# A change to a kernel

A Trainium2 kernel in raw Bass. Each change is traced through the code before it is run; then its result is given, and at the end why.

## The inputs

From the reference program:

~~~python
D_MODEL = 1024
BATCH = 1
SEQ = 512
DEPTH = 1
FOURIER_GROUPS = 4
FOURIER_WIDTH = D_MODEL // 2
FOURIER_GROUP_DIM = FOURIER_WIDTH // FOURIER_GROUPS
MLA_HEADS = 8
QK_NOPE_DIM = 64
QK_ROPE_DIM = 32
V_HEAD_DIM = (D_MODEL // 2) // MLA_HEADS
Q_LORA_RANK = 384
KV_LORA_RANK = 256
Q_BLOCK = 128
ROPE_THETA = 10000.0
D_FF = 2816
NORM_EPS = 1e-6
N_ADA = 9
W_IN_COLS = FOURIER_WIDTH + Q_LORA_RANK + KV_LORA_RANK + QK_ROPE_DIM + 2 * D_MODEL
SPLIT_1 = FOURIER_WIDTH
SPLIT_2 = SPLIT_1 + Q_LORA_RANK
SPLIT_3 = SPLIT_2 + KV_LORA_RANK
SPLIT_4 = SPLIT_3 + QK_ROPE_DIM
HEAD_DIM = 64
NSA_HEADS = 8
NSA_KV = 2
DSA_HEADS = 8
IDX_HEADS = 4
IDX_DIM = 64
CMP_LEN = 32
CMP_STRIDE = 16
CMP_HIDDEN = 2 * HEAD_DIM
SLC_LEN = 64
SLC_TOPN = 16
WIN = 512
DSA_TOPK = 256
D_FF_2 = 4 * D_MODEL
D_MIX = (NSA_HEADS + DSA_HEADS) * HEAD_DIM
EPS = 1e-6
SLC_Q_BLOCK = 16
NEG = -1e30
NSA_COLS = [NSA_HEADS * HEAD_DIM] + [NSA_KV * HEAD_DIM] * 6 + [NSA_HEADS * 3]
D_IN = sum(IN_COLS)
def setup_inputs(seed=0):
    out = dict(first_inputs(seed))
    for name, value in second_inputs(seed + 1).items():
        if name != "x":
            out[name + "_2"] = value
    return out
def setup_inputs(seed=0):
    import zlib
    import numpy as np
    out = dict(_drawn_inputs(seed))
    spreads = {}
    factors = {'ada_b': 4.127,
     'ffn1_norm': 8.0,
     'mix_norm': 8.0,
     'q_norm': 8.0,
     'w_q_up': 8.0,
     'kv_norm': 8.0,
     'w_kv_up': 4.817,
     'w_mla_out': 4.517,
     'ffn2_norm': 8.0,
     'b_ada_2': 3.469,
     'g_pre_mix_2': 4.467,
     'g_post_mix_2': 8.0,
     'g_pre_ffn_2': 8.0,
     'g_post_ffn_2': 8.0,
     'cmp_pe_k_2': 8.0,
     'cmp_pe_v_2': 56.514,
     'cmp_w1_k_2': 3.105,
     'cmp_w2_k_2': 3.165}
    for name, (base, spread) in spreads.items():
        noise = np.random.default_rng([zlib.crc32(name.encode()), seed]).standard_normal(out[name].shape)
        drawn = base * np.exp(spread * noise) if base else spread * noise
        out[name] = __import__('jax').numpy.asarray(drawn.astype(out[name].dtype))
    for name, factor in factors.items():
        out[name] = (out[name] * factor).astype(out[name].dtype)
    return out
~~~

## The kernel

This version passes the check below. Parts that the changes do not touch are left out, as marked.

~~~python
from contextlib import ExitStack
import numpy as np
import concourse.bass as bass
from concourse import mybir
F32 = mybir.dt.float32
F32R = mybir.dt.float32r
I32 = mybir.dt.int32
ALU = mybir.AluOpType
ACT = mybir.ActivationFunctionType
AX = mybir.AxisListType.X
P = 128
D = 1024
T = 512
NC = D // P
NQ = T // P
# ... lines 16 to 20 left out
NSA_HEADS, NSA_KV, HD = 8, 2, 64
IDX_HEADS = 4
CMP_LEN, CMP_STRIDE = 32, 16
N_CMP = (T - CMP_LEN) // CMP_STRIDE + 1
TOPK = min(256, T // 4)
NEG = -1e30
TAKEN = -3e38
EPS = 1e-6
START = 3
SLOT = 2048
# ... lines 31 to 35 left out
I2 = dict(qn=0, kc=512, vc=640, ks=768, vs=896, kw=1024, vw=1152, gl=1280, qd=1304, kd=1816, vd=1880,
# ... lines 37 to 43 left out
W_FO = W_DFT_S + 2
W_QUP = W_FO + 2
W_KVUP = W_QUP + 2
W_GATE = W_KVUP + 1
W_MLA = W_GATE + 8
# ... lines 49 to 56 stand in the diff
ADA_STEPS = ADA_1 + 6 * D // 256
ADA_STEPS_1 = 38
START_STEPS = (0, 4, 1, 5, 2, 6, 3, 7)
ADA_START = len(START_STEPS)
ROWS = ADA_START // 2
K_ID, K_R64, K_R96, K_CAUSAL, K_CADD, K_CMUL, K_FREQ = 0, 128, 256, 352, 864, 992, 1120
K_COLS = 1122
V_FFN1, V_MIX, V_FFN2, V_FINAL, V_QN, V_KVN, V_ADA1 = 0, 8, 16, 24, 32, 35, 37
V_ADA2, V_PREMIX, V_POSTMIX, V_PREFFN, V_POSTFFN = 128, 176, 184, 192, 200
V_PE = 256
# ... lines 67 to 80 left out
    for qc in range(NQ):
# ... lines 82 to 95 left out
def build(nc, a, out):
# ... lines 97 to 99 left out
    def place(name, shape, dt=F32, at=None):
        n = 4 * int(np.prod(shape[1:]))
        if at is None:
            at = used[0]
            used[0] += -(-n // 32) * 32
        return nc.alloc_sbuf_tensor_at(name, shape, dt, offset=at)
    def sem(name):
        return ctx.enter_context(nc.semaphore(name))
    raw = place("raw", [P, 2, SLOT])
    w_hi = place("w_hi", [P, 2, SLOT], F32R)
    w_lo = place("w_lo", [P, 2, SLOT], F32R)
    xT = place("xT", [P, NC, T])
    h_hi = place("h_hi", [P, NC, T], F32R)
    h_lo = place("h_lo", [P, NC, T], F32R)
    tt = place("tt", [P, 2, T])
# ... lines 115 to 119 left out
    kst = place("kst", [P, K_COLS])
    vec = place("vec", [P, 320])
# ... lines 122 to 128 left out
    def at(kb):
        assert arena + kb * KB <= end, kb
        return int(arena + kb * KB)
# ... lines 132 to 161 left out
    qn = place("qn", [P, 4, T], at=at(0))
    ks = place("ks", [P, T], at=at(8))
    kw = place("kw", [P, T], at=at(12))
    qd = place("qd", [P, 4, T], at=at(16))
    kd = place("kd", [P, T], at=at(24))
    v2 = place("v2", [P, NQ, 320], at=at(26))
    score = place("score", [P, 1152], at=at(31))
    ptc = place("ptc", [P, NSA_KV, T], at=at(36))
# ... lines 170 to 186 stand in the diff
    vc = place("vc", [P, T + CMP_STRIDE], at=at(78.0625))
    qi = place("qi", [P, 2, T], at=at(80.125))
    ki = place("ki", [P, T], at=at(84.125))
    relu = place("relu", [P, 2, T], at=at(86.125))
# ... lines 191 to 197 left out
    ps = ctx.enter_context(nc.psum_tensor("ps", [P, 8, 512], F32))
    B_ADA, B_NORM, B_NORM2 = 4, 5, 6
    id_in, row_summed, row_ready = sem("id_in"), sem("row_summed"), sem("row_ready")
    c_in = sem("c_in")
    start_in = [sem(f"start_in{q}") for q in range(ADA_START)]
    raw_in = [sem("raw_in0"), sem("raw_in1")]
    hi_done = sem("hi_done")
    split_done = sem("split_done")
    tile_used = sem("tile_used")
    x_in = [sem(f"x_in{j}") for j in range(4)]
    kst_in, vec_in, pos_in, w2_in = sem("kst_in"), sem("vec_in"), sem("pos_in"), sem("w2_in")
    set_up = sem("set_up")
    x_tr, vec_tr, vec_ready, c_ready = sem("x_tr"), sem("vec_tr"), sem("vec_ready"), sem("c_ready")
    ada_in = [sem("ada_in0"), sem("ada_in1")]
    ada_summed, ada_mm, mod_read = sem("ada_summed"), sem("ada_mm"), sem("mod_read")
    dve_step = sem("dve_step")
    x_ready, y_ready = sem("x_ready"), sem("y_ready")
    n_sq, n_acc, n_sum, n_std, n_rb = (sem(f"norm_{s}") for s in ("sq", "acc", "sum", "std", "rb"))
    l_sq, l_acc, l_sum, l_std, l_rb = (sem(f"lat_{s}") for s in ("sq", "acc", "sum", "std", "rb"))
    h_t, h_hi_done, h_lo_done = sem("h_t"), sem("h_hi_done"), sem("h_lo_done")
    l_t, l_hi_done, l_lo_done = sem("l_t"), sem("l_hi_done"), sem("l_lo_done")
    ffn = [{s: sem(f"ffn{i}_{s}") for s in ("silu", "hid")} for i in (1, 2)]
    f3 = {s: sem(f"ffn3_{s}") for s in ("relu", "sq", "hid")}
    win_mm, win_hi, win_free = sem("win_mm"), sem("win_hi"), sem("win_free")
    ang, sin_done = sem("ang"), sem("sin_done")
    rp_mm, rp_raw, rp_rot, rp_out = sem("rp_mm"), sem("rp_raw"), sem("rp_rot"), sem("rp_out")
    kv_mm, kv_ev, kr_copied = sem("kv_mm"), sem("kv_ev"), sem("kr_copied")
    at_s, at_nm, at_exp, at_tr, at_ev, at_pv, at_o, at_sum, at_pt = (sem(f"at_{s}") for s in ("s", "nm", "exp", "tr", "ev", "pv", "o", "sum", "pt"))
    o_hi_done, o_lo_done = sem("o_hi_done"), sem("o_lo_done")
    gate_mm, gate_done, yb_mm, yb_read, yb_sum, yb_hi, yb_lo = (
        sem(s) for s in ("gate_mm", "gate_done", "yb_mm", "yb_read", "yb_sum", "yb_hi", "yb_lo"))
    wo_mm = sem("wo_mm")
    nat_mm, nat_sig, nat_ev = sem("nat_mm"), sem("nat_sig"), sem("nat_ev")
# ... lines 231 to 237 stand in the diff
    wo2_mm = sem("wo2_mm")
    ident = kst[:, K_ID:K_ID + P]
    DIRECT = (4, 6)
    ON_DVE = NC - 2
# ... lines 242 to 248 left out
    def w2d(w):
        return w.rearrange("o (k p) m -> p (o k) m", p=P)
    def tile_plan():
        t = {}
        w_in, w_in2 = w2d(a["w_in"]), w2d(a["w_in_2"])
        def whole(src):
            return [(src, 0, src.shape[2], 0)], src.shape[1], src.shape[2]
        for j, (c0, n) in enumerate(((IN_Q, 256), (IN_Q + 256, 256), (IN_KV + P, P + ROPE_1), (0, 256), (256, 256))):
# ... lines 257 to 266 left out
        for j in range(4):
            t[W_OUT + j] = whole(w2d(a["w_out"])[:, :, 256 * j:256 * j + 256])
            t[W_OUT2 + j] = whole(w2d(a["w_out_2"])[:, :, 256 * j:256 * j + 256])
        def parts(*names):
            loads, c = [], 0
            for name, n in names:
                first = I2[name] if isinstance(name, str) else I2[name[0]] + name[1]
                loads.append((w_in2[:, :, first:first + n], c, n, 0))
                c += n
            return loads, NC, c
        t[W_IN2] = parts(("qi", 256))
        t[W_IN2 + 1] = parts(("kd", HD), ("kd", HD), ("ki", HD), ("ki", HD))
        t[W_IN2 + 2] = parts(("vs", 128), ("vw", 128))
        t[W_IN2 + 3] = parts(("gl", 24), ("vd", 64), ("wi", 4))
        for j in range(2):
# ... lines 282 to 294 stand in the diff
    arrived = {}
    for n in range(N_TILES):
        loads_before[n % 2] += len(plan[n][0]) if n in plan else 1
        arrived[n] = 16 * loads_before[n % 2]
    def slot(t, n, kc, cols):
        return t[:, n % 2, 0:kc * cols].rearrange("p (k c) -> p k c", c=cols)
    def ffn_tiles(i):
        w = (W_FFN1, W_FFN2)[i]
        gate_w, up_w, down_w = (w2d(a[f"ffn{i + 1}_w_{s}"]) for s in ("gate", "up", "down"))
# ... lines 304 to 309 left out
    def signal(ins, s, i, per, tiles=1):
        ins.then_inc(tile_used, tiles) if i % per == per - 1 else ins.then_inc(s, 1)
    def wait_product(eng, s, i, per, n0, tiles=1, before=0):
        if i % per == per - 1:
            eng.wait_ge(tile_used, n0 + (i // per + 1) * tiles)
# ... lines 315 to 321 stand in the diff
        else:
            eng.wait_ge(rp_mm, 6 + sum(1 - last for _, last in ROT2[:i + 1]))
    @block.sync
    def _(sp):
        sp.dma_start(kst[:, 0:P], a["kst"][:, 0:P]).then_inc(id_in, 16)
        x_rows = a["x"].rearrange("o (c p) d -> p (o c) d", p=P)
        for j in range(4):
            c = slice(2 * P * j, 2 * P * j + 2 * P)
# ... lines 330 to 340 left out
        def load_tile(n):
            loads, kc, cols = plan[n]
            sp.wait_ge(split_done, n - 1)
            for src, c0, m, p0 in loads:
                sp.dma_start(slot(raw, n, kc, cols)[p0:p0 + src.shape[0], :, c0:c0 + m], src).then_inc(raw_in[n % 2], 16)
        def load_gu(n0, i, w, it0, u, first=False):
            if not first:
                sp.wait_ge(split_done, n0 + 2 * i + u - 1)
            src = w[:, :, bass.ds((i + it0) * 256, 256)]
            sp.dma_start(slot(raw, n0 + u, NC, 256), src).then_inc(raw_in[(n0 + u) % 2], 16)
# ... lines 351 to 354 left out
        for i in range(2):
            halves, gate_w, up_w, down_w = ffn_tiles(i)
            for half, (n0, it0, iters) in enumerate(halves):
# ... lines 358 to 381 left out
                kc = iters
# ... lines 383 to 399 left out
        for half in range(2):
            n0 = W_FFN3 + 16 * half
            with sp.Fori(0, 4) as it:
                for u in range(2):
                    sp.wait_ge(split_done, it * 2 + (n0 + u - 1))
                    src = up_w[:, :, bass.ds(it * 512 + (2048 * half + 256 * u), 256)]
# ... lines 406 to 415 left out
    def _(pool):
        def split(n, kc, cols, i=0, per=0, first=False, rows=P):
            size = kc * cols
            src, hi, lo = (t[0:rows, n % 2, 0:size] for t in (raw, w_hi, w_lo))
# ... lines 420 to 447 left out
        for half in range(2):
# ... lines 449 to 458 left out
    def half_of(t, h, c=None):
        r = HD * (h % 2)
        return t[r:r + HD] if c is None else t[r:r + HD, c]
# ... lines 462 to 485 left out
    ATT = [dict(units=mla_units(), t0=0, u0=0, c0=0, o=o_nat1, p=p1, small=small1),
           dict(units=block2_units(), t0=4 * MLA_HEADS, u0=MLA_HEADS, c0=4, o=o_nat2, p=p2, small=small2)]
    B_S, B_T, B_O, B_PAIR = (0, 1, 2), (3, 5), (6, 7), 4
# ... lines 489 to 496 left out
        return sum(x["last"] and x["h"] % 2 == 1 for x in units[:u + 1])
    @block.tensor
    def _(pe):
        def mm3(o, wh, wl, xh, xl, start, stop):
# ... lines 501 to 509 stand in the diff
        def pair_of_groups(banks, n, h_ready, first_done=None):
            wh, wl = slot(w_hi, n, NC, 256), slot(w_lo, n, NC, 256)
            for k in range(NC):
                pe.wait_ge(h_lo_done, h_ready + k + 1)
                for m in range(2):
                    c = slice(P * m, P * m + P)
                    last = mm3(ps[:, banks[m]], wh[:, k, c], wl[:, k, c], h_hi[:, k], h_lo[:, k], k == 0, k == NC - 1)
                    if first_done is not None and k == NC - 1 and m == 0:
# ... lines 518 to 566 left out
        def start_columns(pair):
            if pair:
                pe.wait_ge(mod_read, pair)
            for q, ready in ((0, row_ready), (1, ada_summed)):
                pe.wait_ge(ready, pair + 1)
                rows = slice(0, (1, P)[q])
# ... lines 573 to 577 left out
        def first_gates(pair):
            wh, wl = slot(w_hi, 0, NC, 256), slot(w_lo, 0, NC, 256)
# ... lines 580 to 596 left out
        def gate_up(i, half, it, tiles=(0, 1)):
# ... lines 598 to 609 left out
        def run_ffn(i):
            f = ffn[i]
            halves = ffn_tiles(i)[0]
            for half, (n0, it0, iters) in enumerate(halves):
# ... lines 614 to 616 left out
                first = i == 0 and half == 0
# ... lines 618 to 623 left out
                with pe.Fori(0, 2) as jj:
                    for jo in range(2):
                        pe.wait_ge(x_ready, jj * 4 + (x0 + 2 * jo - 2))
                        for u in range(2):
# ... lines 628 to 630 left out
                            for m in range(2):
                                last = group(ps[:, 2 * jo + m], n, iters, 256, P * m, P, g_hi, g_lo,
                                             k0=iters * u, start=u == 0, stop=u == 1)
# ... lines 634 to 662 left out
        for gr in range(4):
# ... lines 664 to 687 left out
        for j in range(2):
            n = W_FO + j
            pe.wait_ge(split_done, n + 1)
            wh, wl = slot(w_hi, n, 4, 512), slot(w_lo, n, 4, 512)
# ... lines 692 to 812 left out
        wh, wl = slot(w_hi, W_OUT, NC, 256), slot(w_lo, W_OUT, NC, 256)
        for k in range(NC):
            pe.wait_ge(yb_lo, k + 1)
            for i in range(2):
                c = slice(P * i, P * i + P)
                last = mm3(ps[:, i], wh[:, k, c], wl[:, k, c], h_hi[:, k], h_lo[:, k], k == 0, k == NC - 1)
                if k == NC - 1:
                    signal(last, wo_mm, i, 2)
        for i in range(2, 8):
# ... lines 822 to 825 left out
            signal(group(ps[:, i % 4], n, NC, 256, P * (i % 2), P, h_hi, h_lo), wo_mm, i, 2)
# ... lines 827 to 830 left out
        R64 = kst[:, K_R64:K_R64 + P]
        pend = [None]
        r = [0]
        def flush():
# ... lines 835 to 844 stand in the diff
        def next_tile(n):
            pe.wait_ge(split_done, n + 1)
        n = W_IN2
        next_tile(n)
        pe.wait_ge(rp_raw, 9)
        signal(pair_of_groups((1, 0), n, 24, rp_mm), rp_mm, 1, 2)
        rot(9, R64, P, rp_raw2)
        pend[0], r[0] = 1, 2
        n = W_IN2 + 1
        next_tile(n)
        for c in range(2):
            proj(n, c)
        flush()
        next_tile(W_IN2 + 3)
# ... lines 859 to 868 left out
        pe.wait_ge(rp_out, 9 + 4)
        pe.wait_ge(nat_ev, 4)
        for j in range(12):
# ... lines 872 to 875 left out
            pe.matmul(ps[:, 6 + j % 2, 0:w], half_of(qi, h, h // 2)[:, P * qc:P * qc + P], half_of(ki, h)[:, 0:w],
                      start=True, stop=True).then_inc(ix_mm, 1)
        for j in range(2):
            next_tile(W_IN2 + 4 + j)
            for c in range(2):
                proj(W_IN2 + 4 + j, c)
            n = W_IN2 + 6
        next_tile(n)
        proj(n, 0)
# ... lines 885 to 943 stand in the diff
        for i in range(8):
            n = W_OUT2 + i // 2
            if i % 2 == 0:
                next_tile(n)
            if i >= 4:
                pe.wait_ge(y_ready, i - 3)
            signal(group(ps[:, i % 4], n, NC, 256, P * (i % 2), P, h_hi, h_lo), wo2_mm, i, 2)
        norm_sum(5)
        norm_sum(6)
        for half in range(2):
            n0 = W_FFN3 + 16 * half
            with pe.Fori(0, 4) as it:
                for u in range(2):
# ... lines 957 to 960 left out
                    pair_of_groups((2 * u, 2 * u + 1), n0 + u, 32).then_inc(tile_used, 1)
            pe.wait_ge(f3["relu"], 16 * half + 16 + START)
            n1 = n0 + 8
            with pe.Fori(0, 2) as jj:
                for jo in range(2):
                    pe.wait_ge(y_ready, jj * 4 + (8 * half + 8 + 2 * jo - 2))
                    for u in range(2):
# ... lines 968 to 970 left out
                        for m in range(2):
                            last = group(ps[:, 2 * jo + m], n, NC, 256, P * m, P, g_hi, g_lo,
                                         k0=8 * u, start=u == 0, stop=u == 1)
# ... lines 974 to 1000 left out
    def _(act):
        def rows(v, lo, n, r, c=0):
            src = v.rearrange("o (m p) -> (o m) p", p=P) if len(v.shape) == 2 else v.rearrange("(m p) -> m p", p=P)
# ... lines 1004 to 1086 left out
        def attention(att, oh):
            units, t0, u0, p, small = (att[k] for k in ("units", "t0", "u0", "p", "small"))
            steps = 4 * len(units)
            def exps(t):
# ... lines 1091 to 1095 left out
                src = ps[:, B_S[t % 3], 0:w] if x["mask"] is None else p[:, t % 3, 0:w]
# ... lines 1097 to 1124 left out
        for i in range(8):
            act.wait_ge(yb_sum, i + 1)
            act.copy(h_hi[:, i], tt[:, i % 2]).then_inc(yb_hi, 1)
# ... lines 1128 to 1130 left out
        act.dma_start(pos2[:], a["positions_2"].broadcast_to([P, T])).then_inc(pos_in, 16)
# ... lines 1132 to 1137 left out
        def raw_copy(i):
            wait_rot2(act, i)
            act.wait_ge(rp_out, 9 + i - 1)
            act.copy(rp_raw2[:, (9 + i) % 2], ps[:, (9 + i) % 2]).then_inc(rp_raw, 1)
        for i in range(4):
            raw_copy(i)
        for c in range(NQ):
            wait_product(act, nat_mm, c, NQ, W_IN2 + 2, tiles=2)
            act.activation(gsig[:, c, :], ps[:, 6 + c % 2, 256:280], ACT.Sigmoid).then_inc(nat_sig, 1)
        for j in range(12):
            act.wait_ge(ix_mm, j + 1)
            if j >= 2:
                act.wait_ge(ix_acc, j - 1)
            w = P * (2 + j // 4)
            act.activation(relu[:, j % 2, 0:w], ps[:, 6 + j % 2, 0:w], ACT.Relu).then_inc(ix_relu, 1)
        for i in range(4, 9):
# ... lines 1154 to 1184 stand in the diff
        norm_squares(act, 6, x_ready, X_ATT, xT)
        norm_root(act, 6)
        mod_high(act, 4, 72 + 24)
        for half in range(2):
            n0 = W_FFN3 + 16 * half
            with act.Fori(0, 4) as it:
                for j in range(4):
                    u, m = j // 2, j % 2
                    act.wait_ge(tile_used, it * 2 + (n0 + u + 1))
# ... lines 1194 to 1197 left out
        for m in range(NC):
            act.wait_ge(out_tr, m + 1)
            act.copy(o_nat[:, :, P * m:P * m + P], ps[:, m % 4].rearrange("p (c d) -> p c d", c=NQ)).then_inc(out_ev, 1)
    @block.vector
    def _(dve):
        count = [0]
        def step(ins):
            count[0] = count[0] + 1
            ins.then_inc(dve_step, 1)
            dve.wait_ge(dve_step, count[0])
# ... lines 1208 to 1247 left out
        def weighted_sum(dst, w, c):
            step(dve.tensor_scalar(dst, w[:, 0], cT[:, c, 0:1], None, ALU.mult))
            for j in range(1, NC):
                ins = dve.scalar_tensor_tensor(dst, w[:, j], cT[:, c, j:j + 1], dst, ALU.mult, ALU.add)
# ... lines 1252 to 1264 left out
        for lo, hi in ((0, 109), (128, 208), (256, 320)):
            ins = dve.tensor_copy(vec[:, lo:hi], ps[:, B_NORM2, lo:hi])
# ... lines 1267 to 1361 left out
        for j in range(8):
            g = 10 + j
            dve.wait_ge(win_hi, 4 + j + 1)
            sp2, gr = j % 2, j // 2
# ... lines 1366 to 1439 left out
        def attention(att, oh, ol, between=None):
            units, t0, u0, p, small = (att[k] for k in ("units", "t0", "u0", "p", "small"))
            steps = 4 * len(units)
            def maxima(t):
# ... lines 1444 to 1453 left out
                    step(dve.tensor_tensor_reduce(out=p[:, t % 3, 0:w], in0=s, in1=x["mask"](qc), scale=1.0, scalar=-3e38,
                                                  op0=ALU.add, op1=ALU.max, accum_out=mx))
                dve.tensor_scalar(small[:, 8 + t % 8:9 + t % 8], mx, -x["scale"], None, ALU.mult).then_inc(at_nm, 1)
            def normalised(u):
# ... lines 1458 to 1463 left out
                src = ps[:, B_O[u % 2]].rearrange("p (q d) -> p q d", q=NQ)[:, :, x["at"]:x["at"] + HD]
                rs_all = rs.unsqueeze(2).broadcast_to([P, NQ, HD])
                dst = att["o"][:, :, x["col"]:x["col"] + HD]
                if not x["added"]:
                    dve.tensor_tensor(dst, src, rs_all, ALU.mult).then_inc(at_o, 1)
                else:
# ... lines 1470 to 1472 left out
                    dve.tensor_tensor(new, src, rs_all, ALU.mult).then_inc(at_o, 1)
                    dve.wait_ge(at_o, u0 + u + 1)
                    dve.tensor_tensor(dst, dst, new, ALU.add).then_inc(at_sum, 1)
            def out_low(u):
                pair = finished_pair(att, u)
                if pair is not None:
                    dve.wait_ge(o_hi_done, att["c0"] + pair + 1)
                    dve.tensor_tensor(ol[:, pair], ps[:, B_PAIR], oh[:, pair].bitcast(F32),
                                      ALU.subtract).then_inc(o_lo_done, 1)
            for t in range(steps + 10):
                if t < steps:
                    maxima(t)
                if t % 4 == 0 and 0 <= t // 4 - 2 < len(units):
# ... lines 1486 to 1492 stand in the diff
        attention(ATT[0], o_hi, o_lo)
        for m in range(NC):
            dve.wait_ge(gate_done, m + 1)
            step(dve.tensor_tensor(ya[:, m], ya[:, m], gate[:, m], ALU.mult))
        for m in range(NC + 1):
            if m < NC:
                wait_product(dve, yb_mm, m, 4, W_MLA)
                dve.wait_ge(gate_done, 16)
                dve.tensor_tensor(gate[:, m], ps[:, m % 4], gate[:, 8 + m], ALU.mult).then_inc(yb_read, 1)
# ... lines 1502 to 1504 left out
                dve.tensor_tensor(tt[:, m % 2], gate[:, m], ya[:, m], ALU.add).then_inc(yb_sum, 1)
            if m >= 1:
# ... lines 1507 to 1509 left out
                dve.tensor_tensor(h_lo[:, k], tt[:, k % 2], h_hi[:, k].bitcast(F32), ALU.subtract).then_inc(yb_lo, 1)
        def mix_out(m):
            wait_product(dve, wo_mm, m, 2, W_OUT)
            dve.scalar_tensor_tensor(xT[:, m], ps[:, m % 4], column(mod, 40 + m), xT[:, m],
                                     ALU.mult, ALU.add).then_inc(x_ready, 1)
# ... lines 1515 to 1524 left out
        def final_norm(m):
            dve.scalar_tensor_tensor(xT[:, m], xT[:, m], column(vec, V_FINAL + m), rb[:],
                                     ALU.mult, ALU.mult).then_inc(x_ready, 1)
# ... lines 1528 to 1532 left out
        def rotate2(i, dst):
            rotate(9 + i, P, rp_raw2, tab2, dst)
        rotate2(0, qi[:, 0])
        rotate2(1, qi[:, 1])
        rotate2(2, kd[:])
        rotate2(3, ki[:])
        for t in (kc, vc):
# ... lines 1540 to 1548 stand in the diff
            step(dve.tensor_copy(v2[:, c, 0:256], ps[:, b, 0:256]))
            step(dve.tensor_copy(v2[:, c, 256:320], ps[:, b, 280:344]))
            dve.tensor_scalar(wsc[:, c, :], ps[:, b, 344:348], IDX_HEADS ** -0.5 * 64 ** -0.5, None, ALU.mult).then_inc(nat_ev, 1)
        dve.wait_ge(nat_ev, NQ)
        for j in range(12):
# ... lines 1554 to 1557 left out
            if h == 0:
                dve.tensor_scalar(s, relu[:, j % 2, 0:w], wsc[:, qc, 0:1], None, ALU.mult).then_inc(ix_acc, 1)
            else:
                dve.wait_ge(ix_acc, j)
                dve.scalar_tensor_tensor(s, relu[:, j % 2, 0:w], wsc[:, qc, h:h + 1], s, ALU.mult, ALU.add).then_inc(ix_acc, 1)
            if h == 3:
                dve.wait_ge(ix_acc, j + 1)
                step(dve.tensor_tensor(s, s, causal_mask(qc), ALU.add))
        ROUNDS = TOPK // 8
# ... lines 1567 to 1574 stand in the diff
        selected = [0]
        def select(rounds):
# ... lines 1577 to 1661 stand in the diff
        def out2(m):
            wait_product(dve, wo2_mm, m, 2, W_OUT2)
            dve.tensor_copy(y2[:, m], ps[:, m % 4]).then_inc(y_ready, 1)
        def add_normed(factor, first):
            def chunk(m):
                if m:
                    dve.wait_ge(x_ready, first + m)
                step(dve.scalar_tensor_tensor(tt[:, m % 2], y2[:, m], column(fac, factor + m), rb[:], ALU.mult, ALU.mult))
                dve.tensor_tensor(xT[:, m], xT[:, m], tt[:, m % 2], ALU.add).then_inc(x_ready, 1)
# ... lines 1671 to 1677 left out
        for half in range(2):
            n0 = W_FFN3 + 16 * half
            start = count[0]
            with dve.Fori(0, 4) as it:
                count[0] = it * 4 + start
                for j in range(4):
# ... lines 1684 to 1686 left out
                    dve.tensor_tensor(tt[:, j % 2], sg3[:, j], sg3[:, j], ALU.mult).then_inc(f3["sq"], 1)
# ... lines 1688 to 1724 left out
~~~

## The check

Each version is built for the chip and then run in the instruction-level simulator with its race detector on. The run must end, and the outputs must be finite and agree with the reference within bounds. A version can fail by a data race, a semaphore race, a deadlock, NaN or inf, wrong values, a read of memory that it has not written, or a refusal by the build. The simulator fills memory that was never written with NaN and refuses most reads of bytes that still belong to an earlier tile.

## Change 1, to the kernel above

~~~diff
--- before.py
+++ after.py
@@ -49,8 +49,9 @@
 W_OUT = W_MLA + 2
 W_FFN2 = W_OUT + 4
 W_IN2 = W_FFN2 + FFN_TILES
-W_CMP = W_IN2 + 10
-W_OUT2 = W_CMP + 4
+W_CMP = W_IN2 + 8
+W_QD = W_CMP + 2
+W_OUT2 = W_QD + 2
 W_FFN3 = W_OUT2 + 4
 N_TILES = W_FFN3 + 32
 ADA_1 = 9 * D // 256
@@ -170,17 +171,18 @@
     p2 = place("p2", [P, 3, T], at=at(40))
     o_nat2 = place("o_nat2", [P, NQ, D], at=at(46))
     v_diag = place("v_diag", [P, NSA_KV, 4, HD], at=at(86.5))
-    blk_hi = place("blk_hi", [P, CMP_LEN, NSA_KV, 32], F32R, at=at(46))
-    blk_lo = place("blk_lo", [P, CMP_LEN, NSA_KV, 32], F32R, at=at(54))
+    blk_hi = place("blk_hi", [P, 2, CMP_LEN // 2, NSA_KV * 32], F32R, at=at(46))
+    blk_lo = place("blk_lo", [P, 2, CMP_LEN // 2, NSA_KV * 32], F32R, at=at(54))
+    blk_sum = place("blk_sum", [P, CMP_LEN // 2, NSA_KV * 32], at=at(40))
     gsig = place("gsig", [P, NQ, 24], at=at(62))
     wsc = place("wsc", [P, NQ, 4], at=at(62.5))
     kcmp = place("kcmp", [P, 64], at=at(62.75))
     w2sb = place("w2sb", [P, 3, 64], at=at(63.5))
     hid_k = place("hid_k", [P, 2, 32], at=at(64.25))
     hid_v = place("hid_v", [P, 2, 4, 32], at=at(64.5))
-    cs = place("cs", [P, 2, 256], at=at(65.5))
+    cs = place("cs", [P, 2, 512], at=at(40))
     hid_nat = place("hid_nat", [HD, 2, P], at=at(65.5))
-    c8 = place("c8", [P, 4, 8], at=at(67.5))
+    c8 = place("c8", [P, 7, 16], at=at(67.5))
     tab2 = place("tab2", [P, 2, T], at=at(68))
     rp_raw2 = place("rp_raw2", [P, 2, T], at=at(72))
     kc = place("kc", [P, T + CMP_STRIDE], at=at(76))
@@ -231,7 +233,7 @@
     ix_mm, ix_relu, ix_acc = sem("ix_mm"), sem("ix_relu"), sem("ix_acc")
     vc_ev, blk_t, blk_hi_done, blk_lo_done = sem("vc_ev"), sem("blk_t"), sem("blk_hi_done"), sem("blk_lo_done")
     cm_o, cm_o_ev = sem("cmp_o"), sem("cmp_o_ev")
-    cm_hid, cm_hid_ev, blk_clear = sem("cm_hid"), sem("cm_hid_ev"), sem("blk_clear")
+    cm_hid, cm_hid_ev = sem("cm_hid"), sem("cm_hid_ev")
     cm_gelu, cm_kv, cm_kv_ev = sem("cm_gelu"), sem("cm_kv"), sem("cm_kv_ev")
     cm_s, cm_sub, cm_exp, cm_p, cm_tr, cm_ev = (sem(f"cmp_{s}") for s in ("s", "sub", "exp", "p", "tr", "ev"))
     out_tr, out_ev, out_done = sem("out_tr"), sem("out_ev"), sem("out_done")
@@ -282,13 +284,10 @@
             t[W_IN2 + 4 + j] = parts(*((("qn", HD * h), HD) for h in (2 * j, 2 * j + 4, 2 * j + 1, 2 * j + 5)))
         t[W_IN2 + 6] = whole(w_in2[:, :, I2["kc"]:I2["kc"] + 256])
         t[W_IN2 + 7] = parts(("ks", P), ("kw", P))
-        t[W_IN2 + 8] = whole(w_in2[:, :, I2["qd"]:I2["qd"] + 256])
-        t[W_IN2 + 9] = whole(w_in2[:, :, I2["qd"] + 256:I2["qd"] + 512])
+        for j in range(2):
+            t[W_QD + j] = whole(w_in2[:, :, I2["qd"] + 256 * j:I2["qd"] + 256 * j + 256])
         for j, name in enumerate(("cmp_w1_k_2", "cmp_w1_v_2")):
-            src = a[name].rearrange("o (l d) j -> d (o l) j", d=HD)
-            for u in range(2):
-                part = src[:, 16 * u:16 * u + 16, :]
-                t[W_CMP + 2 * j + u] = [(part, 0, P, 0), (part, 0, P, HD)], 16, P
+            t[W_CMP + j] = whole(w2d(a[name]))
         return t
     plan = tile_plan()
     loads_before = [0, 0]
@@ -315,7 +314,7 @@
         else:
             eng.wait_ge(s, before + i // per * (per - 1) + i % per + 1)
     ROT2 = [(W_IN2 + j, c) for j in (0, 1, 4, 5) for c in (0, 1)] + [(W_IN2 + 6, 0)]
-    ROT2 += [(W_IN2 + j, c) for j in (7, 8, 9) for c in (0, 1)]
+    ROT2 += [(n, c) for n in (W_IN2 + 7, W_QD, W_QD + 1) for c in (0, 1)]
     def wait_rot2(eng, i):
         if ROT2[i][1]:
             eng.wait_ge(tile_used, ROT2[i][0] + 1)
@@ -501,9 +500,11 @@
             pe.matmul(o, wh, xh, start=start, stop=False)
             pe.matmul(o, wh, xl, start=False, stop=False)
             return pe.matmul(o, wl, xh, start=False, stop=stop)
-        def group(o, n, kc, cols, c0, m, xh, xl, k0=0, start=True, stop=True):
+        def group(o, n, kc, cols, c0, m, xh, xl, k0=0, start=True, stop=True, middle=None):
             wh, wl = slot(w_hi, n, kc, cols), slot(w_lo, n, kc, cols)
             for k in range(kc):
+                if middle is not None and k == kc // 2:
+                    middle()
                 last = mm3(o, wh[:, k, c0:c0 + m], wl[:, k, c0:c0 + m], xh[:, k0 + k], xl[:, k0 + k],
                            start and k == 0, stop and k == kc - 1)
             return last
@@ -835,10 +836,10 @@
             if pend[0] is not None:
                 rot(9 + pend[0], R64, P, rp_raw2)
                 pend[0] = None
-        def proj(n, half):
+        def proj(n, half, middle=None):
             i = 9 + r[0]
             pe.wait_ge(rp_raw, i - 1)
-            signal(group(ps[:, i % 2], n, NC, 256, P * half, P, h_hi, h_lo), rp_mm, half, 2)
+            signal(group(ps[:, i % 2], n, NC, 256, P * half, P, h_hi, h_lo, middle=middle), rp_mm, half, 2)
             flush()
             pend[0] = r[0]
             r[0] += 1
@@ -885,59 +886,65 @@
         flush()
         pe.wait_ge(ix_relu, 11)
         group(ps[:, 6], n, NC, 256, P, P, h_hi, h_lo).then_inc(tile_used, 1)
-        for j in range(3):
-            next_tile(W_IN2 + 7 + j)
-            for c in range(2):
-                proj(W_IN2 + 7 + j, c)
+        next_tile(W_IN2 + 7)
+        for c in range(2):
+            proj(W_IN2 + 7, c)
         flush()
+        pe.wait_ge(vc_ev, 1)
         for j in range(2):
             pe.wait_ge(blk_lo_done, j + 1)
-            pe.wait_ge(vc_ev, 1)
-            for u in range(2):
-                n = W_CMP + 2 * j + u
-                next_tile(n)
-                wh, wl = slot(w_hi, n, 16, P), slot(w_lo, n, 16, P)
-                for l in range(16):
-                    bh, bl = (t[:, 16 * u + l].rearrange("p g n -> p (g n)") for t in (blk_hi, blk_lo))
-                    last = mm3(ps[0:2 * 32, (5, 7)[j], 0:P], bh, bl, wh[:, l], wl[:, l],
-                               u == 0 and l == 0, u == 1 and l == 15)
-                last.then_inc(tile_used, 1)
-        for j in range(2):
-            pe.wait_ge(cm_gelu, j + 1)
-            pe.transpose(ps[:, (3, 1)[j], 0:HD], hid_nat[:, j], ident[0:HD, 0:HD]).then_inc(cm_hid, 1)
-        pe.wait_ge(w2_in, 48)
-        pe.wait_ge(cm_hid_ev, 2)
-        pe.matmul(ps[:, 6, 0:64], w2sb[:, 0:2, :], hid_k[:, :, :], start=True, stop=True)
-        for gr in range(2):
-            last = pe.matmul(ps[:, 6, 64 + 64 * gr:128 + 64 * gr], hid_v[:, gr, :, :], w2sb[:, 2, :],
-                             start=True, stop=True)
-        last.then_inc(cm_kv, 1)
-        pe.wait_ge(cm_kv_ev, 1)
-        pe.wait_ge(rp_out, 9 + 15)
-        for qc in range(NQ):
-            if qc >= 2:
-                pe.wait_ge(cm_sub, qc - 1)
-            for h in range(NSA_HEADS):
-                gr = h // 4
-                last = pe.matmul(ps[:, 5 - qc % 2 + 2 * gr, 32 * (h % 4):32 * (h % 4) + 32],
-                                 half_of(qn, gr, h % 4)[:, P * qc:P * qc + P],
-                                 half_of(kcmp, gr)[:, 32 * gr:32 * gr + 32], start=True, stop=True)
-            last.then_inc(cm_s, 1)
-        for qc in range(NQ):
-            pe.wait_ge(cm_p, qc + 1)
-            if qc >= 2:
-                pe.wait_ge(cm_ev, qc - 1)
+            n = W_CMP + j
+            next_tile(n)
+            wh, wl = slot(w_hi, n, 16, P), slot(w_lo, n, 16, P)
+            for l in range(CMP_LEN // 2):
+                last = mm3(ps[0:2 * 32, (5, 7)[j], 0:P], blk_hi[:, j, l], blk_lo[:, j, l], wh[:, l], wl[:, l],
+                           l == 0, l == CMP_LEN // 2 - 1)
+            last.then_inc(tile_used, 1)
+        def hidden_turn():
+            for j in range(2):
+                pe.wait_ge(cm_gelu, j + 1)
+                pe.transpose(ps[:, (4, 6)[j], 0:HD], hid_nat[:, j], ident[0:HD, 0:HD]).then_inc(cm_hid, 1)
+        def keys_values():
+            pe.wait_ge(w2_in, 48)
+            pe.wait_ge(cm_hid_ev, 2)
+            pe.matmul(ps[:, 5, 0:64], w2sb[:, 0:2, :], hid_k[:, :, :], start=True, stop=True)
             for gr in range(2):
-                last = pe.transpose(ps[:, 3 * (qc % 2), P * gr:P * gr + P], cs[:, qc % 2, P * gr:P * gr + P], ident)
+                last = pe.matmul(ps[:, 5, 64 + 64 * gr:128 + 64 * gr], hid_v[:, gr, :, :], w2sb[:, 2, :],
+                                 start=True, stop=True)
+            last.then_inc(cm_kv, 1)
+        def cmp_scores():
+            pe.wait_ge(cm_kv_ev, 1)
+            pe.wait_ge(rp_out, 9 + 8)
+            for qc in range(NQ):
+                for h in range(NSA_HEADS):
+                    gr, hh = h % 2, h // 2
+                    last = pe.matmul(ps[:, 4 + qc // 2 + 2 * gr, P * (qc % 2) + 32 * hh:P * (qc % 2) + 32 * hh + 32],
+                                     half_of(qn, gr, hh)[:, P * qc:P * qc + P],
+                                     half_of(kcmp, gr)[:, 32 * gr:32 * gr + 32], start=True, stop=True)
+                if qc % 2:
+                    last.then_inc(cm_s, 1)
+        next_tile(W_QD)
+        proj(W_QD, 0, hidden_turn)
+        proj(W_QD, 1, keys_values)
+        next_tile(W_QD + 1)
+        proj(W_QD + 1, 0, cmp_scores)
+        proj(W_QD + 1, 1)
+        flush()
+        pe.wait_ge(cm_sub, 2)
+        for b in range(2):
+            pe.wait_ge(cm_p, b + 1)
+            for gr in range(2):
+                for q in range(2):
+                    last = pe.transpose(ps[:, 4 + b, P * (2 * gr + q):P * (2 * gr + q) + P],
+                                        cs[:, b, P * (2 * q + gr):P * (2 * q + gr) + P], ident)
             last.then_inc(cm_tr, 1)
         for qc in range(NQ):
-            pe.wait_ge(cm_ev, qc + 1)
-            if qc >= 2:
-                pe.wait_ge(cm_o_ev, qc - 1)
+            pe.wait_ge(cm_ev, qc // 2 + 1)
             for gr in range(NSA_KV):
-                last = pe.matmul(ps[:, 1 + qc % 2, 4 * HD * gr:4 * HD * gr + 4 * HD], ptc[:, gr, P * qc:P * qc + P],
+                last = pe.matmul(ps[:, (6, 7, 4, 5)[qc], 4 * HD * gr:4 * HD * gr + 4 * HD], ptc[:, gr, P * qc:P * qc + P],
                                  v_diag[:, gr, :, :], start=True, stop=True)
             last.then_inc(cm_o, 1)
+        pe.wait_ge(rp_out, 9 + 15)
         pe.wait_ge(cm_o_ev, NQ)
         attention(ATT[1])
         pe.wait_ge(o_lo_done, 12)
@@ -1154,31 +1161,30 @@
             raw_copy(i)
         act.wait_ge(tile_used, W_IN2 + 7)
         act.copy(vc[:, 0:T], ps[:, 6]).then_inc(vc_ev, 1)
-        for i in range(9, 15):
-            raw_copy(i)
-            if i in (10, 14):
-                j = (i - 10) // 4
-                act.wait_ge(blk_clear, 2)
-                act.wait_ge(blk_t, 2 * j + 2)
-                if j:
-                    act.wait_ge(tile_used, W_CMP + 2)
-                for gr in range(2):
-                    rows = slice(HD * gr, HD * gr + HD)
-                    last = act.copy(blk_hi[rows, :, gr, :], tt[rows].rearrange("p a (l n) -> p (a l) n", n=32))
-                last.then_inc(blk_hi_done, 1)
+        def blocks_high(j):
+            act.wait_ge(blk_t, j + 1)
+            act.copy(blk_hi[:, j], blk_sum[:]).then_inc(blk_hi_done, 1)
+        blocks_high(0)
+        raw_copy(9)
+        blocks_high(1)
+        raw_copy(10)
         for j in range(2):
-            act.wait_ge(tile_used, W_CMP + 2 * j + 2)
+            act.wait_ge(tile_used, W_CMP + j + 1)
             act.activation(hid_nat[:, j], ps[0:HD, (5, 7)[j], 0:P], ACT.Gelu_apprx_tanh).then_inc(cm_gelu, 1)
-        for qc in range(NQ):
-            act.wait_ge(cm_sub, qc + 1)
-            act.activation(cs[:, qc % 2], cs[:, qc % 2], ACT.Exp, scale=HD ** -0.5).then_inc(cm_exp, 1)
-        for qc in range(NQ):
-            act.wait_ge(cm_tr, qc + 1)
-            act.copy(ptc[:, :, P * qc:P * qc + P],
-                     ps[:, 3 * (qc % 2), 0:2 * P].rearrange("p (g q) -> p g q", g=2)).then_inc(cm_ev, 1)
+        raw_copy(11)
+        raw_copy(12)
+        for b in range(2):
+            act.wait_ge(cm_sub, b + 1)
+            act.activation(cs[:, b], cs[:, b], ACT.Exp, scale=HD ** -0.5).then_inc(cm_exp, 1)
+        raw_copy(13)
+        raw_copy(14)
+        for b in range(2):
+            act.wait_ge(cm_tr, b + 1)
+            act.copy(ptc[:, :, 2 * P * b:2 * P * b + 2 * P],
+                     ps[:, 4 + b].rearrange("p (g q) -> p g q", g=2)).then_inc(cm_ev, 1)
         for qc in range(NQ):
             act.wait_ge(cm_o, qc + 1)
-            act.copy(o_nat2[:, qc, 0:NSA_HEADS * HD], ps[:, 1 + qc % 2]).then_inc(cm_o_ev, 1)
+            act.copy(o_nat2[:, qc, 0:NSA_HEADS * HD], ps[:, (6, 7, 4, 5)[qc]]).then_inc(cm_o_ev, 1)
         attention(ATT[1], h_hi)
         norm_squares(act, 5, y_ready, 0, y2)
         norm_root(act, 5)
@@ -1486,7 +1492,7 @@
                     normalised(t // 4 - 2)
                 if t % 4 == 1:
                     out_low(t // 4 - 3)
-                if between and t % 3 == 2:
+                if between and t % 2 == 1:
                     between(1)
         dve.wait_ge(rp_out, 9)
         dve.wait_ge(l_hi_done, 5)
@@ -1540,9 +1546,6 @@
             step(dve.memset(t[:, T:T + CMP_STRIDE], 0.0))
         step(dve.memset(hid_k[:], 0.0))
         step(dve.memset(hid_v[:], 0.0))
-        for t in (blk_hi, blk_lo):
-            dve.memset(t[:].bitcast(F32), 0.0).then_inc(blk_clear, 1)
-        dve.wait_ge(blk_clear, 2)
         for c in range(NQ):
             dve.wait_ge(nat_sig, c + 1)
             b = 6 + c % 2
@@ -1567,8 +1570,8 @@
         def select_round(i):
             qc, r = 1 + i // ROUNDS, i % ROUNDS
             s = score[:, SCORE_AT[qc]:SCORE_AT[qc] + P * (qc + 1)]
-            step(dve.max(c8[:, 3, :], s))
-            step(dve.match_replace(out=s, in_to_replace=c8[:, 3, :], in_values=s, imm_value=TAKEN))
+            step(dve.max(c8[:, 6, 0:8], s))
+            step(dve.match_replace(out=s, in_to_replace=c8[:, 6, 0:8], in_values=s, imm_value=TAKEN))
             if r == ROUNDS - 1:
                 step(dve.tensor_scalar(s, s, TAKEN / 2, NEG, ALU.is_gt, ALU.mult))
         step(dve.memset(v_diag[:], 0.0))
@@ -1577,85 +1580,86 @@
             for _ in range(min(rounds, 3 * ROUNDS - selected[0])):
                 select_round(selected[0])
                 selected[0] += 1
-        for i in range(4):
-            rotate2(4 + i, qn[:, i])
-            select(2)
-        rotate2(8, kc[:, 0:T])
-        select(2)
-        for i, t in enumerate((ks, kw)):
-            rotate2(9 + i, t[:])
-            select(2)
         def blocks(j):
             src = (kc, vc)[j]
             if j:
                 dve.wait_ge(vc_ev, 1)
-            dve.wait_ge(rp_out, 9 + 9)
             v = src[:].rearrange("p (a b) -> p b a", b=CMP_STRIDE)
-            for c in range(2):
-                pe_col = vec[:, V_PE + 32 * j + 16 * c:V_PE + 32 * j + 16 * c + 16].unsqueeze(2).broadcast_to([P, 16, 32])
-                dve.tensor_tensor(tt[:, c].rearrange("p (l n) -> p l n", n=32), v[:, :, c:c + 32], pe_col,
-                                  ALU.add).then_inc(blk_t, 1)
-        def blocks_low(j):
-            dve.wait_ge(blk_t, 2 * j + 2)
-            dve.wait_ge(blk_hi_done, j + 1)
             for gr in range(2):
                 rows = slice(HD * gr, HD * gr + HD)
-                last = dve.tensor_tensor(blk_lo[rows, :, gr, :], tt[rows].rearrange("p a (l n) -> p (a l) n", n=32),
-                                         blk_hi[rows, :, gr, :].bitcast(F32), ALU.subtract)
-            last.then_inc(blk_lo_done, 1)
+                for odd in range(2):
+                    to = slice(HD * odd, HD * odd + HD)
+                    for c in range(2):
+                        l0 = V_PE + 32 * j + 16 * c + odd
+                        pe_col = vec[rows, l0:l0 + 15:2].unsqueeze(2).broadcast_to([HD, 8, 32])
+                        ins = dve.tensor_tensor(blk_sum[to, 8 * c:8 * c + 8, 32 * gr:32 * gr + 32],
+                                                v[rows, odd::2, c:c + 32], pe_col, ALU.add)
+            ins.then_inc(blk_t, 1)
+        def blocks_low(j):
+            dve.wait_ge(blk_t, j + 1)
+            dve.wait_ge(blk_hi_done, j + 1)
+            dve.tensor_tensor(blk_lo[:, j], blk_sum[:], blk_hi[:, j].bitcast(F32), ALU.subtract).then_inc(blk_lo_done, 1)
             dve.wait_ge(blk_lo_done, j + 1)
-        dve.wait_ge(rp_out, 9 + 11)
+        for i in range(4):
+            rotate2(4 + i, qn[:, i])
+            select(4)
+        rotate2(8, kc[:, 0:T])
+        dve.wait_ge(rp_out, 9 + 9)
         blocks(0)
+        select(2)
         blocks_low(0)
-        for i in range(4):
-            rotate2(11 + i, qd[:, i])
-            select(3)
-        dve.wait_ge(rp_out, 9 + 15)
         blocks(1)
-        select(4)
+        select(2)
         blocks_low(1)
+        select(1)
+        for i, t in enumerate((ks, kw)):
+            rotate2(9 + i, t[:])
+            select(1)
         dve.wait_ge(cm_hid, 1)
-        dve.tensor_copy(hid_k[:, :, 0:N_CMP], ps[:, 3, 0:HD].rearrange("p (g n) -> p g n", n=32)[:, :, 0:N_CMP]).then_inc(cm_hid_ev, 1)
+        dve.tensor_copy(hid_k[:, :, 0:N_CMP], ps[:, 4, 0:HD].rearrange("p (g n) -> p g n", n=32)[:, :, 0:N_CMP]).then_inc(cm_hid_ev, 1)
         dve.wait_ge(cm_hid, 2)
-        dve.tensor_copy(hid_v[:, :, :, 0:N_CMP], ps[:, 1, 0:HD].rearrange("p (g n) -> p g n", n=32)[:, :, 0:N_CMP]
+        dve.tensor_copy(hid_v[:, :, :, 0:N_CMP], ps[:, 6, 0:HD].rearrange("p (g n) -> p g n", n=32)[:, :, 0:N_CMP]
                         .unsqueeze(2).broadcast_to([P, NSA_KV, 4, N_CMP])).then_inc(cm_hid_ev, 1)
         dve.wait_ge(cm_kv, 1)
-        step(dve.tensor_copy(kcmp[:], ps[:, 6, 0:64]))
+        step(dve.tensor_copy(kcmp[:], ps[:, 5, 0:64]))
         for r in range(4):
             rows = slice(32 * r, 32 * r + 32)
-            last = dve.tensor_copy(v_diag[rows, :, r, :], ps[rows, 6, 64:192].rearrange("p (g d) -> p g d", g=NSA_KV))
+            last = dve.tensor_copy(v_diag[rows, :, r, :], ps[rows, 5, 64:192].rearrange("p (g d) -> p g d", g=NSA_KV))
         last.then_inc(cm_kv_ev, 1)
-        def per_head(col, qc):
-            return c8[:, col, :].unsqueeze(2).broadcast_to([P, 8, 32])
-        def mask8(first, qc):
-            return kst[:, first + 32 * qc:first + 32 * qc + 32].unsqueeze(1).broadcast_to([P, 8, 32])
+        def per_head(col):
+            return c8[:, col, :].unsqueeze(2).broadcast_to([P, 16, 32])
         def heads(t):
             return t.rearrange("p (h n) -> p h n", n=32)
-        def cmp_scores(qc):
-            s = heads(cs[:, qc % 2])
-            dve.wait_ge(cm_s, qc + 1)
-            if qc >= 2:
-                dve.wait_ge(cm_tr, qc - 1)
+        def cmp_scores(b):
+            s = cs[:, b]
+            dve.wait_ge(cm_s, b + 1)
+            mask = kst[:, K_CADD + 64 * b:K_CADD + 64 * b + 64].rearrange("p (q n) -> p q n", n=32).unsqueeze(2).broadcast_to([P, 2, 4, 32])
             for gr in range(2):
-                mask = kst[:, K_CADD + 32 * qc:K_CADD + 32 * qc + 32].unsqueeze(1).broadcast_to([P, 4, 32])
-                ins = dve.tensor_tensor(s[:, 4 * gr:4 * gr + 4], heads(ps[:, 5 - qc % 2 + 2 * gr, 0:128]), mask, ALU.add)
+                ins = dve.tensor_tensor(s.rearrange("p (q g h n) -> p q g h n", q=2, g=2, n=32)[:, :, gr],
+                                        ps[:, 4 + b + 2 * gr, 0:256].rearrange("p (q h n) -> p q h n", q=2, n=32), mask, ALU.add)
             step(ins)
-            step(dve.tensor_reduce(c8[:, 0, :], s, AX, ALU.max))
-            dve.tensor_tensor(s, s, per_head(0, qc), ALU.subtract).then_inc(cm_sub, 1)
-        def cmp_probs(qc):
-            s = heads(cs[:, qc % 2])
-            dve.wait_ge(cm_exp, qc + 1)
-            step(dve.tensor_reduce(c8[:, 1, :], s, AX, ALU.add))
-            step(dve.reciprocal(c8[:, 1, :], c8[:, 1, :]))
-            g = gsig[:, qc, :].rearrange("p (h b) -> p h b", b=3)[:, :, 0]
-            step(dve.tensor_tensor(c8[:, 2, :], c8[:, 1, :], g, ALU.mult))
-            step(dve.tensor_tensor(s, s, mask8(K_CMUL, qc), ALU.mult))
-            dve.tensor_tensor(s, s, per_head(2, qc), ALU.mult).then_inc(cm_p, 1)
-        for qc in range(NQ + 1):
-            if qc < NQ:
-                cmp_scores(qc)
-            if qc >= 1:
-                cmp_probs(qc - 1)
+            step(dve.tensor_reduce(c8[:, b, :], heads(s), AX, ALU.max))
+            dve.tensor_tensor(heads(s), heads(s), per_head(b), ALU.subtract).then_inc(cm_sub, 1)
+        def cmp_probs(b):
+            s = cs[:, b]
+            dve.wait_ge(cm_exp, b + 1)
+            step(dve.tensor_reduce(c8[:, 2 + b, :], heads(s), AX, ALU.add))
+            step(dve.reciprocal(c8[:, 2 + b, :], c8[:, 2 + b, :]))
+            g = gsig[:, 2 * b:2 * b + 2, :].rearrange("p q (h b) -> p q h b", b=3)[:, :, :, 0]
+            step(dve.tensor_tensor(c8[:, 4 + b, :].rearrange("p (q h) -> p q h", q=2),
+                                   c8[:, 2 + b, :].rearrange("p (q h) -> p q h", q=2), g, ALU.mult))
+            if b == 0:
+                none = kst[:, K_CMUL:K_CMUL + 32].unsqueeze(1).broadcast_to([P, 8, 32])
+                step(dve.tensor_tensor(heads(s[:, 0:256]), heads(s[:, 0:256]), none, ALU.mult))
+            dve.tensor_tensor(heads(s), heads(s), per_head(4 + b), ALU.mult).then_inc(cm_p, 1)
+        rotate2(11, qd[:, 0])
+        for b in range(2):
+            cmp_scores(b)
+        rotate2(12, qd[:, 1])
+        for b in range(2):
+            cmp_probs(b)
+        for i in range(2, 4):
+            rotate2(11 + i, qd[:, i])
         dve.wait_ge(rp_out, 9 + 15)
         dve.wait_ge(cm_o_ev, NQ)
         attention(ATT[1], h_hi, h_lo, between=select)
~~~

### Trace

1. Hunks in order.
 - W_CMP moves from W_IN2+10 to W_IN2+8 and holds two tiles. W_QD is new at W_IN2+10, W_OUT2 at W_IN2+12.
 - Buffers: blk_hi/blk_lo are reshaped. blk_sum and a wider cs sit at kb 40, c8 becomes [P,7,16].
 - blk_clear goes, with its memsets and waits.
 - tile_plan: qd tiles get W_QD, and w1 loads as `whole(w2d(...))`.
 - ROT2 names the new tiles.
 - PE: `group`/`proj` gain `middle`. The compression product is folded to 16 steps, and transposes, keys, scores and outputs move to banks 4 to 7.
 - ACT: blocks_high, gelu, exp and copies are reordered among the raw_copy calls.
 - DVE: `between` goes to odd t. blocks, rotations, select counts and the compression softmax are rewritten.

2. Space. blk_sum is 16·64·4 = 4096 bytes, kb 40–44; cs is 2·512·4 = 4096, the same range; p2 covers 40–46. blk_hi is 2·16·64·4 = 8192, kb 46–54, and blk_lo 54–62, under o_nat2 (46–62). c8 is 448 bytes from 67.5, ending at 67.9375, below tab2 at 68. Lines 132–161 and 191–197 are left out, so other names at kb 40 are not visible.

3. Do the aliases at kb 40 meet? blocks(1) overwrites blk_sum after blocks_low(0), which waits blk_hi_done 1 (ACT's read) and its own blk_lo_done 1. cs is first written in cmp_scores(0), after blocks_low(1) waited blk_hi_done 2 and blk_lo_done 2. p2 is written in attention, after DVE waits cm_o_ev 4; that follows PE's transposes of cs, cm_tr and ACT's copies. ACT's own part is ordered by `act.wait_ge(cm_tr, b + 1)`. All three lifetimes are disjoint. o_nat2 over blk_hi: ACT writes it after cm_o, long after PE finished W_CMP+1.

4. Weight fold. w2d gives tile[p,k,m] = w[128k+p]; with row = 64l+d, l = 2k + p//64. kc·cols = 16·128 = 2048, exactly SLOT. blk_sum[64·odd+d, 8c+i, 32gr+n] = v[64gr+d, odd+2i, c+n] + pe column 16c+odd+2i. Token = 16(n+c)+odd+2i = 16n+l, l = 16c+odd+2i, so k = l//2 = 8c+i. The layouts agree. Last trip, j=1, c=1, odd=1: l0 = 256+32+16+1 = 305, stop 320, step 2, eight columns 305..319 of 320. The a index reaches 32 of 33, the padded tail that the memset fills. Both 64-row halves of blk_sum and all 64 columns are written, so the lost memset leaves no hole; the slot n=31 is dropped by `[:, :, 0:N_CMP]`.

5. Is the partition shift legal? in0 and pe_col start at 64·gr, out at 64·odd. Both SBUF inputs share a quadrant, so the Trainium skill's VectorE page does not make it an A in its hang model. That page judges inputs and output by separate start quadrants, so a shifted output only holds the instruction. The single `blk_t` increment rides the last of eight DVE instructions; the DVE queue is strict FIFO.

6. Tile counts. PE finishes W_IN2+7 with tile_used = W_IN2+8 = W_CMP; the two products make W_CMP+1 and W_CMP+2 = W_QD; gelu waits W_CMP+j+1. ROT2 entries 11..14 are (W_QD,0),(W_QD,1),(W_QD+1,0),(W_QD+1,1); raw_copy(12) waits tile_used W_QD+1, raw_copy(14) W_QD+2, both as `signal` gives. Entry 9 asks rp_mm 6+6 = 12, unchanged. The sp and pool loops over these tiles are left out; `arrived` follows `len(plan[n][0])`, which adapts to one load.

7. Can the three engines lock? First part: rp_out 18 needs rot(17), which PE issued in the flush before the vc group. DVE then does blocks(0). ACT: blocks_high(0), raw_copy(9) (rp_out 17), blocks_high(1) (needs DVE blocks(1), only vc_ev beyond that), raw_copy(10) (rp_out 18). PE's flushes want rp_raw 19 and 20 from those two copies. DVE reaches rotate2(9), rotate2(10) after blocks_low(1), and both rots have been issued. No cycle here.

8. Second part. PE proj(W_QD,0) waits rp_raw 19, then hidden_turn waits cm_gelu 2; ACT runs gelu before raw_copy(11), so it does not need this group's end. proj(W_QD,1): rp_raw 20, then cm_hid_ev 2 from DVE after rotate2(10). Its flush rot(20) wants rp_raw 21, raw_copy(11), needing rp_out 19. proj(W_QD+1,0) middle wants cm_kv_ev 1 and rp_out 17 (rotations 0..7, so all qn). Its flush wants rp_raw 22, raw_copy(12), rp_out 20. DVE rotate2(11) uses rot(20); cmp_scores take cm_s 1, 2; rotate2(12) uses rot(21), which needs no exp. ACT exps follow cm_sub 1, 2, then raw_copy(13) (rp_out 21) and raw_copy(14) (rp_out 22, rotate2(12)). The final flush gets rp_raw 24. The rot body is left out; the waits seen all clear.

9. PSUM banks. Groups use 0/1. Compression: 5 and 7; transposes 4 and 6 after vc_ev cleared 6; keys in 5 after cm_gelu 2. Scores: gr 0 to banks 4/5, gr 1 to 6/7, after cm_kv_ev 1, when DVE's reads of 4, 5 and 6 are done and ACT's read of 7 is done. K=64 operands at partitions 0 and 64 are different row tiles, and the PSUM page warns against those sharing a bank; successive heads go 4,6,4,6, so none share. Transposes to 4+b follow cm_sub 2, after DVE's score reads. Outputs (6,7,4,5): qc=2 waits cm_ev 2, past ACT's copies of bank 4; qc=3 uses 5 under cm_ev 2. The accumulating groups in 0/1 are untouched by first-matmul clears in 4 to 7.

10. Layout of scores: cs index = 256q+128g+32h+n; PE reads `P * (2 * q + gr)`, writes `P * (2 * gr + q)`; ACT splits as g then 256 tokens into ptc 256b. The gate view [P,2,8] is q then head = 4g+h, matching c8's 16. Multiplying K_CMUL only for qc=0: later queries (128 up) each have a visible block, so their masked exps are already 0 given CADD at NEG. The mask contents are left out, yet the sum before K_CMUL shows CADD does the masking.

11. Selection. TOPK = 128, ROUNDS = 16, 48 rounds. Before attention: 16+2+2+1+2 = 23. The remaining 25 fall at odd t and end at t=49; the earlier scheme had 30 done and ended at t=53. Fewer are done early (t=17: 32 against 36), but a unit's four steps cover all query blocks, so only completion decides, and it comes sooner. Unit order is left out. c8[:,6] is not shared with columns 0..5.

12. Same-engine hazards: kc is read after `dve.wait_ge(rp_out, 9 + 9)`; kcmp and reductions use step; in-place subtract is read after cm_exp. All closed.

13. Weighing: no fault was met. The riskiest new access is blk_sum/cs at kb 40, closed inside the printed lines by the blk_hi_done and blk_lo_done waits in blocks_low; what remains open is hidden tenants of kb 40 and the hidden load and split loops. The forecast is that the version passes.

Verdict before the run: it passes the check (chance of passing: 82 in 100).

### Result

The version passed the check. It also gave the right result on a Trainium2 chip.

## Why change 1 passed

A near version failed with a data race:

~~~text
PsumBankConflict: PSUM bank conflict (core 0): PE WRITE(ps) and the earlier DVE READ(ps) both use PSUM bank 2, partitions 0-31, and nothing orders them: the earlier instruction is DVE instruction #1148 and engine PE is only synchronized with DVE instructions through #1146.
Prior Instruction I-11561 : DVE TensorTensor wait:S[rp_rot]>=23 out=[dt.float32@tt_55_set+512:[[1024, 128], [1, 512]]] in=[dt.float32@ps_set+1024:[[4096, 128], [1, 512]], dt.float32@tab2_119_set+512:[[1024, 128], [1, 512]]] op=AluOpType.mult  update:S[dve_step]++1
[cut]
~~~

From that version to this one:

~~~diff
--- before.py
+++ after.py
@@ -945,4 +945,5 @@
                                  v_diag[:, gr, :, :], start=True, stop=True)
             last.then_inc(cm_o, 1)
+        pe.wait_ge(rp_out, 9 + 15)
         pe.wait_ge(cm_o_ev, NQ)
         attention(ATT[1])
@@ -1492,5 +1493,5 @@
                 if t % 4 == 1:
                     out_low(t // 4 - 3)
-                if between and t % 3 == 2:
+                if between and t % 2 == 1:
                     between(1)
         dve.wait_ge(rp_out, 9)
~~~

The easiest break is the handover of PSUM bank 2 from the last rotations to `attention(ATT[1])`, whose scores use `B_S` = (0, 1, 2). The old kernel had `pe.wait_ge(rp_out, 9 + 15)` before the compression scores. This change lowers that wait to `9 + 8` and lets DVE run `rotate2(11 + i, qd[:, i])` for i = 2, 3 after `cmp_probs`. PE's later waits reach DVE through `cm_p` 2 and, by way of ACT's `cm_o_ev`, through `rp_out` 22 (raw_copy(14)), and no further. Neither covers rotations 13 and 14. `pe.wait_ge(rp_out, 9 + 15)` before `wait_ge(cm_o_ev, NQ)` does.

The near version lacks that line. Its message names a DVE multiply waiting `rp_rot` >= 23, reading `ps_set+1024` (bank 2) with `tab2`: rotation index 22, so rotate2(13) into `qd[:, 2]`. PE was ordered only through #1146, likely the end of `cmp_probs(1)`; the reader is #1148. The PE write is likely an attention score. The rule comes from the message and agrees with the PSUM page: two engines on one bank and quadrant need an order.

The `between` cadence also differs; its effect alone is not run. The passing version's compression work stays in banks 4 to 7 with its own waits.

The trace in hindsight. The forecast was right, but the deciding place was not examined. Step 9 checks the groups in 0/1 and compression in 4 to 7; the rotation bank 2, reused by `B_S`, is missing. Step 8 names the lowered wait, `rp_out` 17, but only for the qn rotations; no step takes up the `rp_out` 24 wait now placed before `attention(ATT[1])`. Step 13 names kb 40 as the riskiest access, a different place from the near version's fault. The counts recomputed (ROT2 entries, `rp_mm` 12, 23 early rounds against 30, end at t=49 against 53, pe columns 305 to 319) hold. Steps 2, 6, 8 and 11 rested partly on left-out lines: tenants of kb 40, load and split loops, the rot body, unit order. The pass settles those doubts for the checker, and the chip run gave the right result.

To carry over. When a wait is lowered or moved so that work can overlap, list every PSUM bank its old value protected, and check that the next writer of each bank still waits for the last read by the other engine.
